# A change to a kernel

A Trainium2 kernel in Tile. Each change is traced through the code before it is run; then its result is given, and at the end why.

## The inputs

From the reference program:

~~~python
D_MODEL = 1024
BATCH = 1
SEQ = 1024
DEPTH = 1
HEAD_DIM = 64
HEADS_PER_GROUP = 4
DILATED_GROUPS = ((128, 1), (512, 4), (2048, 16))
N_GROUPS = len(DILATED_GROUPS)
N_ATTN_HEADS = N_GROUPS * HEADS_PER_GROUP
ATTN_WIDTH = N_ATTN_HEADS * HEAD_DIM
ATTN_OUT_WIDTH = HEADS_PER_GROUP * HEAD_DIM
ROT_DIM = HEAD_DIM // 4
ROPE_THETA = 500000.0
BLOCK = 128
POOL_WINDOWS = (2, 4, 8, 16)
POOL_GROUP_WIDTH = 128
POOL_WIDTH = len(POOL_WINDOWS) * POOL_GROUP_WIDTH
N_BRANCHES = 2
IN_WIDTH = 3 * ATTN_WIDTH + POOL_WIDTH + N_BRANCHES * D_MODEL
D_FF = 2816
RMS_EPS = 1e-6
kernel_name = "hybrid_dilated_attn_pool_macaron_block"
_drawn_inputs = setup_inputs
def setup_inputs(seed: int = 0) -> dict:
    key = jax.random.key(seed)
    ks = jax.random.split(key, 20)
    f32 = jnp.float32
    def nrm(k, shape, fan_in):
        return jax.random.normal(k, shape, f32) * (fan_in ** -0.5)
    def gain(k, shape):
        return 1.0 + 0.02 * jax.random.normal(k, shape, f32)
    L = DEPTH
    return {
        "x": jax.random.normal(ks[0], (BATCH, SEQ, D_MODEL), f32),
        "ffn1_norm": gain(ks[1], (L, D_MODEL)),
        "ffn1_w1": nrm(ks[2], (L, D_MODEL, D_FF), D_MODEL),
        "ffn1_w3": nrm(ks[3], (L, D_MODEL, D_FF), D_MODEL),
        "ffn1_w2": nrm(ks[4], (L, D_FF, D_MODEL), D_FF),
        "mix_norm": gain(ks[5], (L, D_MODEL)),
        "w_in": nrm(ks[6], (L, D_MODEL, IN_WIDTH), D_MODEL),
        "w_branch_attn": nrm(ks[7], (L, ATTN_OUT_WIDTH, D_MODEL), ATTN_OUT_WIDTH),
        "w_branch_pool": nrm(ks[8], (L, POOL_WIDTH, D_MODEL), POOL_WIDTH),
        "pool_w": nrm(ks[9], (L, len(POOL_WINDOWS), POOL_GROUP_WIDTH, POOL_GROUP_WIDTH), POOL_GROUP_WIDTH),
        "pool_scale": gain(ks[10], (L, POOL_WIDTH)),
        "w_out": nrm(ks[11], (L, D_MODEL, D_MODEL), D_MODEL),
        "ffn2_norm": gain(ks[12], (L, D_MODEL)),
        "ffn2_w1": nrm(ks[13], (L, D_MODEL, D_FF), D_MODEL),
        "ffn2_w3": nrm(ks[14], (L, D_MODEL, D_FF), D_MODEL),
        "ffn2_w2": nrm(ks[15], (L, D_FF, D_MODEL), D_FF),
        "final_norm": gain(ks[16], (D_MODEL,)),
    }
def setup_inputs(seed=0):
    import zlib
    import numpy as np
    out = dict(_drawn_inputs(seed))
    spreads = {}
    factors = {'ffn1_norm': 6.117,
     'mix_norm': 5.766,
     'pool_scale': 17.093,
     'ffn2_norm': 24.269,
     'final_norm': 8.19}
    for name, (base, spread) in spreads.items():
        noise = np.random.default_rng([zlib.crc32(name.encode()), seed]).standard_normal(out[name].shape)
        drawn = base * np.exp(spread * noise) if base else spread * noise
        out[name] = __import__('jax').numpy.asarray(drawn.astype(out[name].dtype))
    for name, factor in factors.items():
        out[name] = (out[name] * factor).astype(out[name].dtype)
    return out
~~~

## The kernel

This version passes the check below. Parts that the changes do not touch are left out, as marked.

~~~python
import math
from contextlib import ExitStack
import numpy as np
import concourse.bass as bass
import concourse.tile as tile
from concourse import mybir
from concourse._compat import with_exitstack
F32 = mybir.dt.float32
F32R = mybir.dt.float32r
AF = mybir.ActivationFunctionType
OP = mybir.AluOpType
AX = mybir.AxisListType
P = 128
S = 1024
D = 1024
NT = S // P
KT = D // P
# ... lines 18 to 20 left out
HALF = 512
HD = 64
# ... lines 23 to 36 left out
class Stream:
    def __init__(self, nc, pool):
        self.nc, self.pool = nc, pool
        self.pieces, self.tiles = [], {}
        self.depth = self.n_loaded = self.n_used = self.n_back = self.end = 0
        self.apart, self.n_apart, self.places = set(), 0, 0
# ... lines 43 to 73 left out
PAIRS = [slice(j, min(j + 2, NPAIR)) for j in range(0, NPAIR, 2)]
APART = (13, 14, 22, 23, 37, 38)
class Product:
    def __init__(self, left, right, loads, drops, to):
        self.left, self.right, self.loads, self.drops, self.to = left, right, loads, drops, to
DOWN = [
    Product(2, ((0, 1), (1, 1), OP.subtract), [(0, 1), (1, 1)], [(0, 1)], [((0, 1), 1), ((1, 1), 1)]),
    Product(4, ((1, 1),), [], [], [((0, 0), -1), ((0, 1), 1)]),
    Product(0, ((0, 0), (1, 1), OP.add), [(0, 0)], [(1, 1)], [((0, 0), 1), ((1, 1), 1)]),
    Product(3, ((1, 0), (0, 0), OP.subtract), [(1, 0)], [(0, 0)], [((0, 0), 1), ((1, 0), 1)]),
# ... lines 84 to 127 left out
):
    nc = tc.nc
    ve, ac, gp, pe = nc.vector, nc.scalar, nc.gpsimd, nc.tensor
# ... lines 131 to 133 left out
    keep = ctx.enter_context(sbuf("keep", "right"))
# ... lines 135 to 140 left out
        return keep.tile([P, 1024], F32, tag="tmp", bufs=TMP_BUFS, name=name)
    def row(name):
        return keep.tile([P, 1024], F32, tag="raw", bufs=RAW_BUFS, name=name)
    def h_tile(name):
        return keep.tile([P, D], F32, tag="h", bufs=NT, name=name)
# ... lines 146 to 153 left out
    h_dram = [[dram.tile([P, D], F32, name=f"h{i}_dram{t}") for t in range(NT)] for i in range(2)]
    def load_gain(src, name):
        t = keep.tile([P, D], F32, tag="gain", bufs=1, name=f"gain_{name}")
# ... lines 157 to 165 left out
        by = w2.rearrange("(j o p) c -> o p j c", o=2, p=P)
# ... lines 167 to 209 left out
    def inverse(t):
        st = inv[t]
        ve.tensor_scalar(st[:, 0:1], st[:, 0:1], 1.0 / D, EPS, op0=OP.mult, op1=OP.add)
        gp.tensor_tensor(st[:, 1:2], st[:, 0:1], mhalf, op=OP.pow)
# ... lines 214 to 217 left out
    def norm_rows(t, gain, name, alloc=row):
# ... lines 219 to 223 left out
    SUMS = ("t4", "b22", "b11", "t2", "b21", "t3", "t1")
    LOWS, HIGHS = slice(0, HALF), slice(HALF, S)
# ... lines 226 to 230 left out
    class Sevens:
        def __init__(self, name, X, fw, fs=None):
            self.name, self.X, self.fw, self.fs = name, X, fw, fs or fw
            self.n_lo = 0
            self.terms = (0, 1, 2)
            self.led = {}
        def half_tile(self, tag, n):
            return self.fs.tile([P, HALF], F32, tag=tag, bufs=4, name=f"{tag}_{self.name}{n}")
        def split(self, src, n, eng=None):
# ... lines 240 to 242 left out
            eng = eng or (ve if self.n_lo % 3 == 0 else gp)
            eng.tensor_tensor(w[:, 1], src, w[:, 0].bitcast(F32), op=OP.subtract)
            return w
        def product(self, p, w, x, start=True):
            hi, lo = self.X[x]
            order = [(k, q) for q in self.terms for k in range(4)]
            for n, (k, q) in enumerate(order):
                r = slice(k * P, (k + 1) * P)
                a, b = three((w[:, 0, r], w[:, 1, r]), (hi[:, k, :], lo[:, k, :]))[q]
                pe.matmul(p, a, b, start=(start and n == 0), stop=(n == 11), skip_group_check=not start)
    ORDER = (1, 6, 2, 7, 5, 4, 3)
    class Quad:
        def __init__(self, sv, n):
            self.sv, self.n = sv, n
            self.a = []
            self.bank, self.w, self.src = {}, {}, {}
            self.s1 = None
# ... lines 260 to 262 left out
        def operand(self, m, eng=None):
            self.summed(m)
            self.w[m] = self.sv.split(self.src.pop(m), f"{self.n}{m}", eng)
        def summed(self, m, whole=True, eng=ve):
# ... lines 267 to 272 left out
            n, half_tile = self.n, self.sv.half_tile
            if m == 1:
                src = a11
            elif m == 2:
                src = a12
            elif m == 4:
                src = a22
            elif m == 6:
                if self.s1 is None:
                    self.s1 = half_tile("s", f"{n}1")
                    ve.tensor_tensor(self.s1, a21, a22, op=OP.add)
                if not whole:
                    return
                self.s2 = half_tile("s", f"{n}2")
                eng.tensor_tensor(self.s2, self.s1, a11, op=OP.subtract)
                src = self.s2
            elif m == 7:
                src = half_tile("s", f"{n}3")
                ve.tensor_tensor(src, a11, a21, op=OP.subtract)
            elif m == 5:
                src = self.s1
            else:
                src = half_tile("s", f"{n}4")
                ve.tensor_tensor(src, a12, self.s2, op=OP.subtract)
            self.src[m] = src
        def run(self, m, back=True):
            if m not in self.w:
                self.operand(m)
            w, n = self.w.pop(m), self.n
            x = {1: "b11", 2: "b21", 3: "b22", 4: "t4", 5: "t1", 6: "t2", 7: "t3"}[m]
            key = {1: "x", 2: "x", 5: "v", 3: "v"}.get(m, m)
            first = key not in self.bank
            if first:
                self.bank[key] = bank("mm" if key in ("x", "v") else "acc", f"u_{self.sv.name}{n}{m}")
            self.sv.product(self.bank[key], w, x, start=first)
            if m == 3 and back:
                raws.back(2)
            return self.bank[key]
    class Rows:
        def __init__(self, X, what, src, t, tag="acc", p=None, eng=ac):
            q = t % 4
            self.hi, self.lo = (v[:, :, q * P:(q + 1) * P] for v in X[what])
            p = self.flat = bank(tag, f"x_{what}_{t}") if p is None else p
            self.p = p.rearrange("p (k q) -> p k q", k=4)
            for k in range(4):
                pe.transpose(self.p[:, k, :], src[:, k * P:(k + 1) * P], ident)
            if eng is ac:
                ac.activation(self.hi, self.p, AF.Copy)
            else:
                eng.tensor_copy(self.hi, self.p)
        def lower(self):
            ve.tensor_tensor(self.lo, self.p, self.hi.bitcast(F32), op=OP.subtract)
# ... lines 325 to 334 stand in the diff
    class Entry:
        def __init__(self, sv, todo, low, more):
            self.sv, self.todo, self.low, self.more = sv, todo, low, more
            self.banks = {}
        def operand(self, i):
            if i < len(self.todo):
                self.todo[i][0].operand(self.todo[i][1], gp)
        def out(self, i):
            self.todo[i][2](self.todo[i][1], self.banks.pop(i))
        def product(self, i):
            self.banks[i] = self.todo[i][0].run(self.todo[i][1])
        def run(self, high, after, first=0):
            X = self.sv.X
# ... lines 348 to 354 stand in the diff
                ve.tensor_tensor(t2, s.flat, t1, op=OP.subtract)
# ... lines 356 to 427 stand in the diff
            self.sv, self.j, self.sums = sv, j, sums
            self.place_of = [h_tile if spare else tmp, h_tile if early else tmp]
            self.u2 = (lambda n: h_tile(f"u2_{n}")[:, :HALF]) if spare else (lambda n: sv.half_tile("u", n))
            self.y = []
            self.A, self.B = Quad(sv, f"{j}a"), Quad(sv, f"{j}b")
            self.u = {}
            self.led = sv.led.get(j)
            self.order = ORDER if self.led is None else (2, *(m for m in ORDER if m not in (1, 2)))
        def place(self, row, cols):
            while len(self.y) <= row:
                self.y.append(self.place_of[len(self.y)](f"y_{self.sv.name}{self.j}_{len(self.y)}"))
            return self.y[row][:, cols]
        def fetch_a(self):
            if self.led is not None:
                nc.sync.dma_start(self.place(0, slice(HALF, S)), self.led[0])
        def fetch_b(self):
            if self.led is not None:
                self.u[2] = self.u2(f"{self.j}2")
                nc.sync.dma_start(self.u[2], self.led[1])
        def a(self, m):
            self.a_out(m, self.A.run(m))
        def b(self, m):
            self.b_out(m, self.B.run(m))
        def a_out(self, m, p):
            lows, highs = slice(0, HALF), slice(HALF, S)
            u2 = self.place(0, highs)
            if m == 1:
                ac.activation(u2, p, AF.Copy)
            elif m == 6:
                ve.tensor_tensor(u2, p, u2, op=OP.add)
            elif m == 2:
                c = self.place(0, lows)
                if self.led is not None:
                    ve.tensor_tensor(c, p, u2, op=OP.add)
                    p = c
                ac.activation(c, p, AF.Silu)
            elif m == 7:
                ve.tensor_tensor(self.place(1, lows), p, u2, op=OP.add)
            elif m == 5:
                c22 = self.place(1, highs)
                ve.tensor_tensor(c22, p, self.place(1, lows), op=OP.add)
                ac.activation(c22, c22, AF.Silu)
            elif m == 4:
                u3 = self.place(1, lows)
                ve.scalar_tensor_tensor(u3, p, -1.0, u3, op0=OP.mult, op1=OP.add)
                ac.activation(u3, u3, AF.Silu)
            else:
                ve.tensor_tensor(u2, p, u2, op=OP.add)
                ac.activation(u2, u2, AF.Silu)
        def b_out(self, m, p):
            lows, highs = slice(0, HALF), slice(HALF, S)
# ... lines 479 to 484 left out
            elif m == 2:
                c = self.place(0, lows)
                if self.led is not None:
                    u[3] = self.sv.half_tile("u", f"{j}3")
# ... lines 489 to 491 left out
            elif m == 7:
                if 3 not in u:
                    u[3] = self.sv.half_tile("u", f"{j}3")
                ve.tensor_tensor(u[3], p, u[2], op=OP.add)
            elif m == 5:
                c = self.sv.half_tile("u", f"{j}4")
# ... lines 498 to 511 left out
        def parts(self, place=None, apart=False):
# ... lines 513 to 517 left out
            both = (place or row)(f"gb_{self.sv.name}{j}")
# ... lines 519 to 524 left out
            e = both[:, lows] if place else self.sv.half_tile("u", f"{j}5")
            sums = ((6, a12, a12, a22, OP.subtract), (5, a21, a21, a11, OP.subtract), (0, e, a11, a22, OP.add))
# ... lines 527 to 533 left out
    def up(sv, sums, between, name, room, begun):
        with tc.manual_schedule():
# ... lines 536 to 538 left out
            then = Pair(sv, len(begun), sums)
            ahead = [(w, m) for _, w, m, _ in items] + [(then.A, m) for m in ORDER[:2]]
            parts, res = [], []
            for k, (q, w, m, out) in enumerate(items):
# ... lines 543 to 545 left out
                ahead[k + 2][0].operand(ahead[k + 2][1])
                res.append(w.run(m))
                if m == last:
                    raws.depth = 6 if q is not begun[-1] else 4
                if k > 0:
# ... lines 551 to 554 left out
                    if p is not q:
# ... lines 556 to 562 left out
        for j in range(len(begun), NPAIR - 1):
            q, then = then or Pair(sv, j, sums), None
# ... lines 565 to 571 left out
            if j + 1 in sv.led:
                then = Pair(sv, j + 1, sums)
# ... lines 574 to 576 left out
            if j == NPAIR - 2:
                end = Pair(sv, NPAIR - 1, sums)
                for m in ORDER[:2]:
                    end.A.operand(m)
# ... lines 581 to 583 left out
        d = Down(name, sums, sv.half_tile, end)
        with tc.manual_schedule():
# ... lines 586 to 588 left out
            for k, (w, m, out) in enumerate(items):
                if k + 2 < n:
                    items[k + 2][0].operand(items[k + 2][1])
# ... lines 592 to 614 left out
    class Down:
        def __init__(self, name, sums, half_tile, pair):
            self.name, self.sums, self.half_tile = name, sums, half_tile
            self.parts = pair.parts(self.place)
            self.steps = [(m, s) for m in range(len(DOWN)) for s in range(len(PAIRS))]
            self.held, self.g, self.ops, self.banks = {}, {}, {}, {}
            self.n_lo = 0
            self.last_shared = len(self.steps) - (2 if name == "f1" else len(PAIRS))
            self.right, self.apart = {}, set()
            downs.append(self)
            raws.places = 0
# ... lines 626 to 638 left out
        def split(self, side, srcs, n):
# ... lines 640 to 644 left out
            eng = gp if self.n_lo % 4 == 0 and 1 < n < self.last_shared else ve
            at = 0
            for src in srcs:
# ... lines 648 to 650 left out
                for q in range(n if eng is gp else 1):
                    o = slice(q, q + 1) if eng is gp else slice(0, n)
                    d = slice(at + o.start, at + o.stop)
                    eng.tensor_tensor(lo[:, d], src[:, o], hi[:, d].bitcast(F32), op=OP.subtract)
                at += n
            return hi, lo
        def sums_w(self, i):
# ... lines 658 to 668 left out
            for a in range(self.size(i)):
                t = self.half_tile("s", f"w{i}_{a}").rearrange("p (a c) -> p a c", a=1)
# ... lines 671 to 684 left out
        def multiply(self, i, t):
            m, s = self.steps[i]
            if m not in self.banks:
                self.banks[m] = [bank(("mm", "acc")[m % 2], f"d_{self.name}{m}_{q}") for q in range(4)]
            (a, w), size = self.ops[i], self.size(i)
            ts = slice(t * P, (t + 1) * P)
            for j in range(size):
                first, last = s == 0 and j == 0, s == len(PAIRS) - 1 and j == size - 1
                for q, (l, r) in enumerate(three(tuple(v[:, j, ts] for v in a), tuple(v[:, j, :] for v in w))):
                    pe.matmul(self.banks[m][t], l, r, start=(first and q == 0), stop=(last and q == 2))
# ... lines 695 to 698 left out
        def run(self, pool, after, tick=None):
            def half_tile(tag, n):
                return pool.tile([P, HALF], F32, tag=tag, bufs=4, name=f"{tag}_{self.name}{n}")
            self.half_tile = half_tile
            n = len(self.steps)
            done = []
            for i, (m, s) in enumerate(self.steps):
# ... lines 706 to 714 left out
                ahead = tick is None and m == len(DOWN) - 1 and i + 2 < n
# ... lines 716 to 723 left out
                if m == len(DOWN) - 1 and tick is None:
# ... lines 725 to 736 left out
                if tick is not None:
# ... lines 738 to 746 left out
    X = sums_of_x(scope.enter_context(sbuf("x1")), "f1", SUMS)
    for t in range(NT):
# ... lines 749 to 752 left out
    gain_row = keep.tile([P, D], F32, tag="gain", bufs=1, name="gain_ffn1")
# ... lines 754 to 757 left out
    square = X["t1"][0][:, 0:2, :].rearrange("p k c -> p (k c)")
# ... lines 759 to 761 left out
    def load_all():
        def features(kk):
            nc.sync.dma_start(led_x[kk], x_t[0, kk])
        def weight(q):
            nc.sync.dma_start(led_in[q // 2][:, q % 2], (w1a, w3a)[q % 2][2 * LED[q // 2]][:, LOWS])
# ... lines 767 to 786 left out
    def pre_run(sv, todo, first, low):
        return Entry(sv, [(*((q.A, m, q.a_out), (q.B, m, q.b_out))[k],) for q, m in todo for k in range(2)], low,
                     lambda n, part=0: first.A.summed(6, part > 1, gp) if part else first.A.operand((6, 7)[n]))
    def begin_up1():
        load_all()
        idle = bank("mm", "idle")
# ... lines 793 to 799 left out
        def gains(b):
            return spread(bank("acc", f"gain{b}"), [gain1[:, k:k + 1] for k in range(4 * b, 4 * b + 4)])
        def gain_copy(b):
            ac.activation(gain_row[:, (LOWS, HIGHS)[b]], g[b], AF.Copy)
        r = {}
        def rows(t, what, c, tag="acc", eng=ac):
            r[t] = Rows(X, what, h[t][:, c], t, tag, eng=eng)
        def first_scaled(t):
            ve.scalar_tensor_tensor(h[t][:, LOWS], h[t][:, LOWS], inv[t][:, 1:2], g[0], op0=OP.mult, op1=OP.mult)
        xhi, xlo = X["t4"]
        kept = [sv1.half_tile("s", f"led{q}") for q in range(4)]
        means = sv1.half_tile("u", "means")
        led_w, led_p = {}, {}
        def led_high(k, eng=ac):
            if eng is ac:
# ... lines 815 to 817 left out
        def led_low(k):
            ve.scalar_tensor_tensor(xlo[:, k], led_x[k // 2][:, k % 2], gain1[:, k:k + 1], xhi[:, k].bitcast(F32),
                                    op0=OP.mult, op1=OP.subtract)
# ... lines 821 to 825 left out
        def led_rest(q, c):
            w, src = led_w[q], led_in[q // 2][:, q % 2]
            gp.tensor_tensor(w[:, 1, c], src[:, c], w[:, 0, c].bitcast(F32), op=OP.subtract)
        FRONT, BACK, WHOLE = slice(0, 2 * P), slice(2 * P, HALF), slice(0, HALF)
        count = {}
        def led_run(q, ks, terms):
            w = led_w[q]
            if q not in led_p:
                led_p[q] = bank("mm", f"u_led{q}")
# ... lines 835 to 881 left out
        rows(0, "b11", LOWS)
# ... lines 883 to 886 left out
        r[0].lower()
        inverse(2)
        led_run(2, range(4), (0, 1))
        rows(1, "b11", LOWS, "acc", ve)
# ... lines 891 to 897 left out
        r[1].lower()
        first_scaled(3)
        entry.operand(0)
        r[0].keep(h[0][:, LOWS])
        rows(2, "b11", LOWS)
        r[1].keep(h[1][:, LOWS])
        r[2].lower()
        led_run(3, range(4), (1,))
        rows(3, "b11", LOWS, "mm")
        p = spread(bank("acc", "means"), [inv[t][:, 1:2] for t in range(4)])
        led_run(3, range(4), (2,))
        r[3].lower()
        sv1.terms = (0, 2, 1)
        entry.product(0)
        sv1.terms = (0, 1, 2)
        ac.activation(means, p, AF.Copy)
        entry.operand(1)
        led_scaled(2)
        for t in (2, 3):
            r[t].keep(h[t][:, LOWS])
        for t in (0, 1):
            scaled_part(t, HIGHS, gain_row)
            rows(t, "b21", HIGHS)
        led_scaled(3)
        for t in (2, 3):
            scaled_part(t, HIGHS, gain_row)
        entry.product(1)
        entry.operand(2)
        entry.out(0)
        for t in (2, 3):
            rows(t, "b21", HIGHS)
        for t in (0, 1):
            r[t].lower()
        squares(4, square2)
        entry.operand(3)
        inverse(4)
        r[2].lower()
        entry.product(2)
        entry.out(1)
        r[3].lower()
        entry.operand(4)
        squares(5, square2)
        for t in range(4):
            r[t].keep(h[t][:, HIGHS])
        entry.product(3)
        entry.out(2)
        entry.operand(5)
# ... lines 945 to 953 left out
        def after(t):
            if t + 2 < NT:
# ... lines 956 to 970 left out
    def load_residual():
        for t in range(NT):
# ... lines 973 to 979 left out
    with sbuf("up1", "right") as fp:
        sv1 = Sevens("f1", X, fp)
# ... lines 982 to 1002 left out
    class Mix:
        def __init__(self, sv, q):
            self.kind, self.g, self.hp = MIX[q]
            self.q = q
            self.quad = Quad(sv, f"m{q}")
            self.order = self.g if self.kind in ("qk", "v") else 0
            self.y, self.then = [], None
# ... lines 1010 to 1015 left out
        def out(self, m, p):
            p = from_bank(self.order, p)
            gate = self.kind == "gate"
            if m == 1:
                ac.activation(self.place(0, 1), p, AF.Copy)
            elif m == 6:
                u2 = self.place(0, 1)
                ve.tensor_tensor(u2, p, u2, op=OP.add)
            elif m == 2:
                ac.activation(self.place(0, 0), p, AF.Sigmoid if gate else AF.Copy)
            elif m == 7:
                ve.tensor_tensor(self.place(1, 0), p, self.place(0, 1), op=OP.add)
            else:
                if m == 5:
                    c = self.place(1, 1)
                    ve.tensor_tensor(c, p, self.place(1, 0), op=OP.add)
                elif m == 4:
                    c = self.place(1, 0)
                    ve.scalar_tensor_tensor(c, p, -1.0, c, op0=OP.mult, op1=OP.add)
                else:
                    c = self.place(0, 1)
                    ve.tensor_tensor(c, p, c, op=OP.add)
                if gate:
                    self.then = c
        def activate(self):
            if self.then is not None:
# ... lines 1042 to 1052 left out
        def rotate(self):
# ... lines 1054 to 1060 left out
            places = [qk_dram[u][:, :, :16, c].rearrange("a h r c -> (a h) r c") for c in (LOWS, HIGHS)]
# ... lines 1062 to 1076 left out
        def turn(self):
            yield 1
            for hp in range(HPAIRS):
                u = hp * GROUPS + self.g
                parts = [keep.tile([P, S], F32R, tag="h", bufs=NT, name=f"v{u}_{part}") for part in range(2)]
                for b in range(2):
                    p = bank("acc", f"tv{u}_{b}")
# ... lines 1084 to 1088 left out
                    ve.tensor_tensor(lo, p, hi.bitcast(F32), op=OP.subtract)
# ... lines 1090 to 1093 left out
        def window(self):
            yield 1
            for a in range(2):
# ... lines 1097 to 1111 left out
                ve.scalar_tensor_tensor(src[:, w:], src[:, w:], 1.0 / w, y[:, w:], op0=OP.mult, op1=OP.subtract)
                ve.tensor_tensor(src[:, :w], st[:, :w], y[:, :w], op=OP.subtract)
                yield 1
                hi, lo = part_tile(f"pd{g}_hi"), part_tile(f"pd{g}_lo")
                for c in (LOWS, HIGHS):
                    ac.activation(hi[:, c], src[:, c], AF.Copy)
                    ve.tensor_tensor(lo[:, c], src[:, c], hi[:, c].bitcast(F32), op=OP.subtract)
# ... lines 1119 to 1121 left out
                for c in (LOWS, HIGHS):
                    p = bank("acc", f"pm{g}_{len(ps)}")
# ... lines 1124 to 1127 left out
                    ve.scalar_tensor_tensor(lo[:, c], p, psc[:, g:g + 1], hi[:, c].bitcast(F32),
                                            op0=OP.mult, op1=OP.subtract)
# ... lines 1130 to 1139 left out
        tables[g] = keep.tile([P, 4, 2, P], F32, tag="gain", bufs=1, name=f"table{g}_in")
# ... lines 1141 to 1144 left out
    def split_late(i):
# ... lines 1146 to 1150 left out
        if op is None:
            hi = keep.tile([P, 1024], F32R, tag="tmp", bufs=TMP_BUFS, name=f"late_hi{i}")[:, :n]
        else:
            hi = flat[1].bitcast(F32R)
            for c in (LOWS, HIGHS):
# ... lines 1156 to 1158 left out
        for c in range(0, n, HALF):
            c = slice(c, min(c + HALF, n))
            ac.activation(hi[:, c], w[:, c], AF.Copy)
            gp.tensor_tensor(lo[:, c], w[:, c], hi[:, c].bitcast(F32), op=OP.subtract)
# ... lines 1163 to 1174 left out
    def split_ring(u, n):
        hi, lo, y = ring[u][n // 2]
        c = (LOWS, HIGHS)[n % 2]
        ac.activation(hi[:, c], y[:, c], AF.Copy)
        gp.tensor_tensor(lo[:, c], y[:, c], hi[:, c].bitcast(F32), op=OP.subtract)
    def first_ring():
        load_ring(0, lambda dt, n: keep.tile([P, S], dt, tag="h", bufs=NT, name=n))
# ... lines 1182 to 1185 left out
    def part_tile(name):
        return keep.tile([P, S], F32R, tag="h", bufs=NT, name=name)
    def row_part(name):
        return keep.tile([P, S], F32R, tag="raw", bufs=RAW_BUFS, name=name)
# ... lines 1190 to 1211 left out
    def mix_operand(k, part=0):
        if k < len(items):
# ... lines 1214 to 1216 left out
            if part:
                mixes[q].quad.summed(m, part > 1, gp)
            else:
                mixes[q].quad.operand(m, None if k > 1 else gp)
    entry = Entry(svm, [(q.quad, m, q.out) for j in (0, 2) for m in (1, 2) for q in mixes[j:j + 2]], h[:4],
                  mix_operand)
    with sbuf("steps1", "right") as pool:
# ... lines 1224 to 1227 left out
        def load_rope():
            given.append(own_row("rope")[:, :768])
            nc.sync.dma_start(given[0].rearrange("p (i c) -> p i c", i=GROUPS * NT), c_rope)
        def reorder():
            given.append(own_row("turn")[:, :768])
            src, dst = (v.rearrange("p (b x) -> p b x", b=2 * GROUPS) for v in given)
            gp.tensor_copy(dst.rearrange("p b (c q) -> p b c q", c=16), src.rearrange("p b (q c) -> p b c q", c=16))
        def make_tables(tag):
            tab = own_row("table")[:, :768]
            for c, n in ((0, 4), (4, 2)):
                p = bank(tag, f"table_{c}")
                for j in range(n):
                    pe.transpose(p[:, j * P:(j + 1) * P], given[1][:, (c + j) * P:(c + j + 1) * P], ident)
                ac.activation(tab[:, c * P:(c + n) * P], p[:, :n * P], AF.Copy)
            nc.sync.dma_start(table_dram.rearrange("b m p -> m b p"), tab.rearrange("p (b c) -> p b c", c=P))
        def rows_first(t, tag):
            rs = [Rows(X_mix, "b11", h[t][:, LOWS], t, tag), Rows(X_mix, "b21", h[t][:, HIGHS], t, tag)]
            for r in rs:
                r.lower()
            for r, c in zip(rs, (LOWS, HIGHS)):
                r.keep(h[t][:, c])
        def after1(m, t):
            if m == len(DOWN) - 3:
                nc.sync.dma_start(h_dram[0][t], h[t])
                squares(t, own_row(f"square{t}"))
            elif m == len(DOWN) - 1:
                nc.sync.dma_start(h_dram[0][4 + t], h[4 + t])
                if t < 3:
                    rows_y[4 + t] = tmp(f"hn_mix{4 + t}")
                    squares(4 + t, rows_y[4 + t])
                if 0 < t < 3:
                    inverse(3 + t)
        def scale_in_place(t):
            scaled(t, h[t], gains_of[0])
        tasks = {
            4: [(load_rope,), (load_small,)],
            9: [(reorder,)],
            10: [(make_tables, "mm")],
            31: [(inverse, 0)],
            32: [(inverse, 1), (scale_in_place, 0)],
            33: [(inverse, 2), (scale_in_place, 1), (rows_first, 0, "mm")],
            34: [(inverse, 3), (scale_in_place, 2), (rows_first, 1, "mm")],
            35: [(rows_first, 2, "mm")],
            36: [(scale_in_place, 3)],
            37: [(rows_first, 3, "acc")],
            39: [(entry.operand, 0), (entry.operand, 1)],
        }
        def tick(i):
            for f, *args in tasks.get(i, ()):
                f(*args)
        raws.load()
        with tc.manual_schedule():
            down.run(pool, after1, tick)
    dstack.close()
    X_mix.update(sums_of_x(xstack.enter_context(sbuf("xt")), "mix", ("t2",)))
    X_mix.update(sums_of_x(mstack.enter_context(sbuf("xb")), "mix", ("b22", "t3", "t1", "t4")))
    def high_mix(t, part):
        if part == 0:
            if t > 5:
                inverse(t)
            return
# ... lines 1289 to 1295 stand in the diff
        entry.run(high_mix, after_mix)
        later, results = [], {}
        load_table(0)
        for k in range(len(items) + 4):
            if k - 1 in results and items[k - 1][1] in (1, 5):
                mixes[items[k - 1][0]].out(items[k - 1][1], results.pop(k - 1))
            mix_operand(k + 2)
            if k + 3 < len(items) and items[k + 3][1] in (7, 4):
                mix_operand(k + 3, 2)
            if k - 2 in range(len(items)):
                mixes[items[k - 2][0]].activate()
            if k < len(items):
                q, m = items[k]
                results[k] = mixes[q].quad.run(m)
                if m == 7 and 0 < q <= len(LATE):
                    later.append([k + 1, split_late(q - 1)])
            if k - 1 in results:
                q, m = items[k - 1]
                mixes[q].out(m, results.pop(k - 1))
                if m == 3:
                    later.append([k, mixes[q].finish(), mixes[q].kind])
            for job in list(later):
                if job[0] <= k and not (job[-1] == "pool" and k < len(items) and items[k][1] == 5):
                    wait = next(job[1], 0)
                    job[0] = k + wait
                    if not wait:
                        later.remove(job)
            if k == 7 * 6:
                load_pool_w()
            if k == 7 * 12:
                tables.clear()
                mask = keep.tile([P, 384], F32, tag="gain", bufs=1, name="mask")
                nc.sync.dma_start(mask, c_mask)
            if k == len(items) - 12:
                later.append([k, first_ring()])
            if k == len(items) - 6:
                load_branch(0)
                load_pool(2, "b11", 0)
                load_pool(3, "b11", 1)
            if k == len(items) - 5:
                load_pool(0, "t2", 0)
                load_pool(1, "t2", 1)
            if k == len(items) - 4:
                load_gate(0)
                load_values(0, row_part)
        ac.activation(warm, mhalf, AF.Exp)
    assert not later
    mstack.close()
    mix_stack.close()
    left_b = ExitStack()
    sums_o = left_b.enter_context(sbuf("sums_o"))
    ep = left_b.enter_context(sbuf("weights"))
# ... lines 1348 to 1363 left out
    def first_w_o():
        x, y, how = DOWN[0].right
        for st in range(2):
# ... lines 1367 to 1370 left out
            for q in range(2):
                gp.tensor_tensor(a[:, q], a[:, q], b[:, q], op=how)
                yield
            for q in range(2):
                ac.activation(w[:, 0, q], a[:, q], AF.Copy)
                gp.tensor_tensor(w[:, 1, q], a[:, q], w[:, 0, q].bitcast(F32), op=OP.subtract)
# ... lines 1377 to 1380 left out
    def split_whole(i, eng):
        w, src = w_o_tile(i), w_o_in.pop(i)
        ac.activation(w[:, 0], src, AF.Copy)
        for q in range(2 if eng is gp else 1):
            c = slice(q, q + 1) if eng is gp else slice(0, 2)
            eng.tensor_tensor(w[:, 1, c], src[:, c], w[:, 0, c].bitcast(F32), op=OP.subtract)
    open_w_o()
    rings = right_b.enter_context(sbuf("rings", "right"))
    slots = [(hp, g, i) for hp in range(HPAIRS) for g in ((0, 1, 2), (1, 2, 0))[hp] for i in range(NT)]
# ... lines 1390 to 1395 left out
    def ring_place(n):
# ... lines 1397 to 1399 left out
        def place(dt, name):
            t = places.pop(0)
            return t if dt is F32R else t.bitcast(F32)
        return place
    stats = [att_small.tile([P, GROUPS, NT, 4], F32, name=f"stats{hp}") for hp in range(HPAIRS)]
    own_stats = {}
    st_dram = [[dram.tile([S, 4], F32, name=f"st{hp}_{g}") for g in range(GROUPS)] for hp in range(HPAIRS)]
    def by_token(g, d, v):
        if g == 0:
            return [(d.rearrange("(i p) c -> p i c", p=P), v)]
        if g == 2:
            return [(d.rearrange("(p i) c -> p i c", i=NT), v)]
        by = d.rearrange("(b p r) c -> b p r c", b=2, r=4)
# ... lines 1413 to 1420 left out
    def make_factors(hp, eng):
        st = stats[hp]
        m, l = st[:, :, :, 0:2], st[:, :, :, 2:4]
        top = att_small.tile([P, 1, NT, 2], F32, name=f"top{hp}")
        w = att_small.tile([P, GROUPS, NT, 2], F32, name=f"w{hp}")
        f = att_small.tile([P, GROUPS, NT, 2], F32, name=f"f{hp}")
        every = [P, GROUPS, NT, 2]
        ve.tensor_tensor(top[:, 0], m[:, 0], m[:, 1], op=OP.min)
        ve.tensor_tensor(top[:, 0], top[:, 0], m[:, 2], op=OP.min)
        eng.tensor_tensor(w, top.to_broadcast(every), m, op=OP.subtract)
# ... lines 1431 to 1438 left out
        f_of[hp] = sums_o.tile([P, GROUPS, NT * 2, HD], F32, tag="f", bufs=1, name=f"f_of{hp}")
        for g in range(GROUPS):
            src = f[:, g].rearrange("p i a -> p (i a)")[:, :, None].to_broadcast([P, NT * 2, HD])
            if hp == 0:
                gp.tensor_copy(f_of[hp][:, g], src)
# ... lines 1444 to 1448 left out
    def factor_rows(hp, g, half):
        p = bank("mm", f"fa{hp}_{g}_{half}")
# ... lines 1451 to 1455 left out
    def blocks(g, i):
        return 1 if tokens(g, i)[2] is None else 2
    T = {}
    def scores(q):
        banks = [bank("mm", f"s{q}_{a}") for a in range(2)]
        for s in (2 * q, 2 * q + 1):
# ... lines 1462 to 1467 left out
            for j, (l, r) in enumerate(three((qhi, qlo), (khi, klo))):
                for a in range(2):
                    rows = slice(a * HD, (a + 1) * HD)
                    pe.matmul(ps[a], l[rows, i * P:(i + 1) * P], r[rows, ks], start=(j == 0), stop=(j == 2))
            T[s] = {"s": ps}
    def masked(s):
# ... lines 1474 to 1480 left out
        else:
            if i == 0:
                own_stats[hp, g] = att_small.tile([P, NT, 4], F32, name=f"own_stats{hp}_{g}")
# ... lines 1484 to 1490 left out
    def exponents(s):
# ... lines 1492 to 1497 left out
        if i == NT - 1:
# ... lines 1499 to 1503 left out
    def trans_p(q):
        tiles, n = pair(q)
        banks = [bank("acc", f"tp{q}_{j}") for j in range(-(-n // HALF))]
# ... lines 1507 to 1515 left out
    def split_p(q):
        tiles, n = pair(q)
# ... lines 1518 to 1523 left out
        for p, c0, w in todo:
            ve.tensor_tensor(lo[:, c0:c0 + w], p, hi[:, c0:c0 + w].bitcast(F32), op=OP.subtract)
# ... lines 1526 to 1528 left out
    def values(q, tag="acc"):
        both = outs[q] = bank(tag, f"o{q}")
        for s in (2 * q, 2 * q + 1):
# ... lines 1532 to 1542 left out
            if i == NT - 1:
                del v_of[hp * GROUPS + g]
    own, outs = {}, {}
    def gather(q):
# ... lines 1547 to 1556 left out
        else:
            o = o.rearrange("p (c i) -> p i c", i=NT)[:, i:i + 2]
# ... lines 1559 to 1562 left out
    def combine(hp, half, adds, lower):
        c = (LOWS, HIGHS)[half]
# ... lines 1565 to 1574 left out
        lower.tensor_tensor(lo, o[2], hi.bitcast(F32), op=OP.subtract)
# ... lines 1576 to 1578 left out
    def branch(n):
# ... lines 1580 to 1582 left out
        p = bank("acc", f"yp{n}")
# ... lines 1584 to 1632 left out
    def merge(k):
# ... lines 1634 to 1636 left out
        p = bank("mm", f"ya{k}")
# ... lines 1638 to 1648 left out
        gp.tensor_tensor(merged[half, d % 2][:, d // 2], t[:, 0], t[:, 1], op=OP.add)
# ... lines 1650 to 1654 left out
    def house(s):
        u, i = divmod(s, NT)
# ... lines 1657 to 1664 left out
        if N - 32 <= s < N - 13:
            advance(first)
        if s in (N - 6, N - 5, N - 4):
            load_ya(s - N + 6)
    first = first_w_o()
    with tc.manual_schedule():
# ... lines 1671 to 1674 left out
        factors = [make_factors(hp, eng) for hp, eng in enumerate((gp, ve))]
        combines = [[combine(hp, half, adds, lower) for half in range(2)]
                    for hp, (adds, lower) in enumerate((((gp, gp), gp), ((gp, ve), ve)))]
        splits = {}
        for q in range(N // 2):
# ... lines 1680 to 1699 left out
            u, i = divmod(q, NT // 2)
# ... lines 1701 to 1727 left out
        values(q - 2, "mm")
# ... lines 1729 to 1734 left out
        values(q - 1, "mm")
# ... lines 1736 to 1749 left out
    assert next(fill, None) is None
# ... lines 1751 to 1771 left out
    LEFT = {
        0: ((0, 0), (1, 1), OP.add), 1: ((1, 0), (1, 1), OP.add), 2: ((0, 0),), 3: ((1, 1),),
        4: ((0, 0), (0, 1), OP.add), 5: ((1, 0), (0, 0), OP.subtract), 6: ((0, 1), (1, 1), OP.subtract),
# ... lines 1775 to 1780 left out
    def sum_o(i):
# ... lines 1782 to 1785 left out
        if len(srcs) > 1:
            lefts[i] = scratch(f"o_sum{i}").rearrange("p (a c) -> p a c", a=2)
            for q in range(2):
                gp.tensor_tensor(lefts[i][:, q], srcs[0][:, q], srcs[1][:, q], op=left[2])
# ... lines 1790 to 1794 left out
    def lo_o(i):
        hi, lo = ops[i]
        ve.tensor_tensor(lo, lefts.pop(i), hi.bitcast(F32), op=OP.subtract)
    def split_o(i):
        if i == 0:
            ops[i] = o_parts(i)
            (hi, lo), src = ops[i], lefts.pop(i)
            for q in range(2):
                ac.activation(hi[:, q], src[:, q], AF.Copy)
                ve.tensor_tensor(lo[:, q], src[:, q], hi[:, q].bitcast(F32), op=OP.subtract)
# ... lines 1805 to 1807 left out
    def multiply_o(i, t):
        m, st = divmod(i, 2)
        if m not in banks:
            banks[m] = [bank(("acc", "mm")[m % 2], f"wo{m}_{q}") for q in range(4)]
# ... lines 1812 to 1830 left out
    def rows_first2(t):
        return [Rows(X2, "b11", h[t][:, LOWS], t), Rows(X2, "b21", h[t][:, HIGHS], t)]
    def scaled2(t):
        scaled(t, h[t] if t < 4 else rows_y[t], gain2)
    def lower(t, rs):
        for r in rs:
            r.lower()
        for r, c in zip(rs, (LOWS, HIGHS)):
            r.keep(h[t][:, c])
    with tc.manual_schedule():
# ... lines 1841 to 1865 left out
        for t in range(4, NT):
# ... lines 1867 to 1891 left out
        lo_o(STEPS - 2)
        inverse(1)
        scaled2(0)
        inverse(2)
        scaled2(1)
        inverse(3)
        scaled2(2)
        step_o(STEPS - 4)
        raws.end = len(raws.pieces)
        raws.depth = 4
        raws.load()
        r = [rows_first2(t) for t in range(2)]
        step_o(STEPS - 3, range(2))
        lower(0, r[0])
        hi_o(STEPS - 1)
        scaled2(3)
        lower(1, r[1])
        lo_o(STEPS - 1)
        r.append(rows_first2(2))
        step_o(STEPS - 3, range(2, 4))
        lower(2, r[2])
        r.append(rows_first2(3))
        adds_o(m - 1, range(2))
        lower(3, r[3])
        adds_o(m - 1, range(2, 4))
        entry2.operand(0)
        entry2.operand(1)
        for t in range(4):
            for i in (STEPS - 2, STEPS - 1):
                multiply_o(i, t)
            add_o(m, t)
            nc.sync.dma_start(h_dram[1][4 + t], h[4 + t])
            if t < 3:
                rows_y[4 + t] = tmp(f"hn_f2_{4 + t}")
                squares(4 + t, rows_y[4 + t])
            if t > 0:
                inverse(3 + t)
            if t == 2:
                scaled2(4)
        wo.close()
        m1.close()
        sv2.fs = fs.enter_context(sbuf("fs2", "right"))
        X2.update(sums_of_x(x2.enter_context(sbuf("x2b")), "f2", ("t2", "t3", "t1", "t4", "b22")))
        raws.depth = 5
        raws.load()
        def high2(t, part):
            if part == 0:
                if t > 6:
                    inverse(t)
                return
            if t > 4:
# ... lines 1943 to 1949 stand in the diff
    raws.depth = 6
    raws.load()
    def load_residual2():
        for t in range(NT):
            h[t] = h_tile(f"h{t}_last")
            nc.scalar.dma_start(h[t], h_dram[1][t])
        gains_of.append(load_gain(final_norm, "final"))
    down = up(sv2, sums, load_residual2, "f2", room2, pairs)
    fs.close()
    raws.depth = RAW_BUFS
    final_gain = gains_of[1]
    def own_row(n):
        return pool.tile([P, D], F32, tag="row", bufs=2, name=n)
    ends = {}
    def low_half(t):
        y, st = h_tile(f"n4_{t}"), small.tile([P, 4], F32, tag="nlast", name=f"nst_last{t}")
        ac.activation(y[:, LOWS], h[t][:, LOWS], AF.Square, scale=D ** -0.5, accum_out=st[:, 0:1])
        ends[t] = y, st
        if t == 7:
            with_gain(5)
            with_gain(6)
    def with_gain(t):
        y = ends[t][0]
        ve.tensor_tensor(y[:, LOWS], h[t][:, LOWS], final_gain[:, LOWS], op=OP.mult)
    def high_half(t):
        y, st = ends[t]
        ac.activation(y[:, HIGHS], h[t][:, HIGHS], AF.Square, scale=D ** -0.5, accum_out=st[:, 2:3])
    def power(t):
        y, st = ends[t]
        ve.scalar_tensor_tensor(st[:, 1:2], st[:, 2:3], EPS, st[:, 0:1], op0=OP.add, op1=OP.add)
        gp.tensor_tensor(st[:, 3:4], st[:, 1:2], mhalf, op=OP.pow)
    def send_out(t):
        y, st = ends[t]
        rows = slice(t * P, (t + 1) * P)
        ve.scalar_tensor_tensor(y[:, HIGHS], h[t][:, HIGHS], st[:, 3:4], final_gain[:, HIGHS],
                                op0=OP.mult, op1=OP.mult)
        nc.sync.dma_start(out[rows, HIGHS], y[:, HIGHS])
        if t > 4:
            ac.activation(y[:, LOWS], y[:, LOWS], AF.Copy, scale=st[:, 3:4])
            nc.scalar.dma_start(out[rows, LOWS], y[:, LOWS])
    def send_low(t):
        y, st = ends[t]
        rows = slice(t * P, (t + 1) * P)
        ve.scalar_tensor_tensor(y[:, LOWS], h[t][:, LOWS], st[:, 3:4], final_gain[:, LOWS],
                                op0=OP.mult, op1=OP.mult)
        nc.sync.dma_start(out[rows, LOWS], y[:, LOWS])
    def after2(m, t):
        if m == len(DOWN) - 3:
            rows = slice(t * P, (t + 1) * P)
            nc.sync.dma_start(out[rows, :], norm_rows(t, final_gain, "n4", own_row))
        elif m == len(DOWN) - 2:
# ... lines 2001 to 2017 left out
def _constants():
# ... lines 2019 to 2030 left out
    rope = np.zeros((P, GROUPS * NT, 32), f)
    for g in range(GROUPS):
        for i in range(NT):
            t0, step, _ = tokens(g, i)
            rope[:, g * NT + i] = table[t0 + step * np.arange(P)]
# ... lines 2036 to 2039 left out
def _by_columns(w, first, n):
    b = w[:, first:first + n * P].reshape(KT, P, n, P)
    return np.ascontiguousarray(b.transpose(2, 1, 0, 3)).reshape(n, P, KT * P)
def _layout(i):
# ... lines 2044 to 2056 left out
    for hp in range(HPAIRS):
        for g in range(GROUPS):
            c = (4 * g + 2 * hp) * HD
            cols = np.concatenate([w[:, b + c:b + c + P] for b in (0, 768, 1536)], axis=1)
            rows = cols.reshape(KT, P, 384).transpose(1, 0, 2).reshape(P, 4, 768)
            qkv.append(rows.transpose(1, 0, 2))
# ... lines 2063 to 2092 left out
~~~

## The check

Each version is built for the chip and then run in the instruction-level simulator with its race detector on. The run must end, and the outputs must be finite and agree with the reference within bounds. A version can fail by a data race, a semaphore race, a deadlock, NaN or inf, wrong values, a read of memory that it has not written, or a refusal by the build. The simulator fills memory that was never written with NaN and refuses most reads of bytes that still belong to an earlier tile. Tile gives a tile its slot at its first write; tiles of one tag take their slots in the order in which the code first writes them, while other ready work may be reordered; a deadlock over slots is found when the kernel is built.

## Change 1, to the kernel above

~~~diff
--- before.py
+++ after.py
@@ -325,10 +325,13 @@
         def keep(self, dst):
             ac.activation(dst.rearrange("p (k q) -> p k q", k=4), self.p, AF.Copy)
     class Parts:
-        def __init__(self, X, what, src, t):
+        def __init__(self, X, what, src, t, now=True):
             q = t % 4
             self.hi, self.lo = (v[:, :, q * P:(q + 1) * P] for v in X[what])
             self.src = src.rearrange("p (k q) -> p k q", k=4)
+            if now:
+                self.higher()
+        def higher(self):
             ac.activation(self.hi, self.src, AF.Copy)
         def lower(self, eng=ve):
             eng.tensor_tensor(self.lo, self.src, self.hi.bitcast(F32), op=OP.subtract)
@@ -348,7 +351,7 @@
             def scaled_rows(t):
                 return high(t, 1)
             def first_less(p12, t):
-                t1 = self.sv.half_tile("s", f"t1_{t}")
+                t1 = h[t][:, LOWS]
                 ve.tensor_tensor(t1, p12, self.low[t - 4][:, LOWS], op=OP.subtract)
                 return t1
             def second(s, t1, t2):
@@ -356,72 +359,78 @@
             def third(t2, p, t):
                 ve.tensor_tensor(p, t2, self.low[t - 4][:, LOWS], op=OP.subtract)
             def fourth(t2, t):
-                ve.tensor_tensor(t2, t2, self.low[t - 4][:, HIGHS], op=OP.subtract)
+                t4 = h[t][:, HIGHS]
+                ve.tensor_tensor(t4, t2, self.low[t - 4][:, HIGHS], op=OP.subtract)
+                return t4
             def turned(y, t):
                 p12 = bank("acc", f"x_b12_{t}")
                 for j in range(4):
                     c = slice(j * P, (j + 1) * P)
                     pe.transpose(p12[:, c], y[:, c], ident)
                 return p12
+            def turned_rows(y, t, tag="acc"):
+                return Rows(X, "b22", y[:, HIGHS], t, tag)
             y = scaled_rows(4)
+            self.operand(first + 2)
+            r4 = None
             for t in range(4, NT - 1):
                 i = first + 2 * (t - 4)
                 k = i + 1
                 self.product(i)
-                self.operand(i + 2)
                 high(t + 1, 0)
-                s = Rows(X, "b22", y[:, HIGHS], t)
+                s = turned_rows(y, t)
+                p12 = turned(y, t)
                 self.out(i)
-                p12 = turned(y, t)
+                if r4 is not None:
+                    r4.higher()
+                    r4.lower(gp)
                 t1 = first_less(p12, t)
-                r1 = Parts(X, "t1", t1, t)
                 t2 = bank("acc", f"x_t2_{t}")
                 s.lower()
                 second(s, t1, t2)
-                r1.lower(gp)
                 self.product(k)
                 y = scaled_rows(t + 1)
+                r2 = Parts(X, "t2", t2, t)
+                r1 = Parts(X, "t1", t1, t)
+                third(t2, p12, t)
+                r1.lower(gp)
                 self.operand(k + 2)
-                r2 = Parts(X, "t2", t2, t)
-                third(t2, p12, t)
+                r2.lower()
+                self.out(k)
                 r3 = Parts(X, "t3", p12, t)
-                r2.lower()
                 r3.lower()
-                self.out(k)
+                r4 = Parts(X, "t4", fourth(t2, t), t, False)
                 after(t)
-                fourth(t2, t)
-                if t < NT - 2:
-                    r4 = Parts(X, "t4", t2, t)
-                    if t > 4:
-                        self.more(0, 1)
-                    r4.lower()
+                self.operand(i + 4)
+                if t > 4:
+                    self.more(0, 1)
             t = NT - 1
             i, k = i + 2, k + 2
             self.product(i)
             p12 = turned(y, t)
-            s = Rows(X, "b22", y[:, HIGHS], t, "mm")
+            s = turned_rows(y, t, "mm")
+            r4.higher()
+            r4.lower(gp)
             t1 = first_less(p12, t)
-            r4 = Parts(X, "t4", t2, t - 1)
-            self.more(0, 2)
             t2 = bank("acc", f"x_t2_{t}")
             second(s, t1, t2)
-            r4.lower()
+            self.more(0, 2)
             r2 = Parts(X, "t2", t2, t)
             third(t2, p12, t)
+            self.more(0)
+            self.out(i)
+            r2.lower()
             r3 = Parts(X, "t3", p12, t)
-            self.more(0)
-            r2.lower()
             r3.lower()
             self.product(k)
-            self.out(i)
             r1 = Parts(X, "t1", t1, t)
+            r4 = Parts(X, "t4", fourth(t2, t), t, False)
             self.more(1)
             r1.lower()
-            fourth(t2, t)
-            r4 = Parts(X, "t4", t2, t)
+            r4.higher()
+            self.out(k)
             s.lower()
             r4.lower()
-            self.out(k)
             after(t)
     class Pair:
         def __init__(self, sv, j, sums, early=False, spare=False):
@@ -1289,7 +1298,7 @@
         scaled(t, rows_y[t], gains_of[0])
         return rows_y[t]
     def after_mix(t):
-        if t == 4:
+        if t == 5:
             rows_y[7] = tmp("hn_mix7")
             squares(7, rows_y[7])
     with tc.manual_schedule():
@@ -1943,7 +1952,7 @@
                 scaled2(t)
             return rows_y[t]
         def after_o(t):
-            if t == 4:
+            if t == 5:
                 rows_y[7] = row("hn_f2_7")
                 squares(7, rows_y[7])
         entry2.run(high2, after_o)
~~~

### Trace

1. The diff, hunk by hunk.
 - `Parts.__init__` gains `now=True`; the high copy moves into `higher()`.
 - `first_less`: t1 moves from an "s" half tile to `h[t][:, LOWS]`.
 - `fourth`: the result moves from PSUM `t2` in place to `h[t][:, HIGHS]`.
 - Loop: `operand(first + 2)` moves ahead of it; the r4 of trip t is finished in trip t+1; r1, r2, r3, `out` and `operand` are reordered; `more(0, 1)` runs for every t > 4.
 - Tail: the same reordering, with `out(i)` before `product(k)`.
 - `after_mix` and `after_o`: row 7 is taken at t == 5, in tag "tmp" (mix) and "raw" (f2).

2. Does `h[t]`, t = 4..7, still hold something that is needed? In the mix, `after1` sends `h[4 + t]` to `h_dram[0]`. In f2, `nc.sync.dma_start(h_dram[1][4 + t], h[4 + t])` does the same, and `load_residual2` reloads all eight. Both saves precede the new writes, so Tile orders them as read before write. For f1, `load_residual` loops over all NT rows, with its body left out; `r[t].keep(h[t][:, LOWS])` already destroys rows 0..3 there, so that stage cannot depend on h keeping x.

3. Is `h[t]` read as the norm source after t1 lands? Mix, trip 4: `scaled_rows(4)` precedes the loop, so h[4] is consumed. Trip 4 calls `scaled_rows(5)`, and h[5] is overwritten only in trip 5. Trip 6 calls `scaled_rows(7)`, and h[7] is overwritten in the tail. If f1 scales in place so that y is h[t] (lines left out), `turned_rows(y, t)` and `turned(y, t)` transpose both halves before `first_less`, and fourth comes later still. No reader is lost.

4. Row 7 is taken later: is it ready? `after(5)` runs `squares(7, rows_y[7])`. Trip 6 then runs `high(7, 0)`, which is `inverse(7)` (t > 5 in the mix, t > 6 in f2), and afterwards `scaled_rows(7)`. Rows 4..6 were squared earlier (`if t < 3`). Taking the slot one trip later lets rows_y[5] go as well as rows_y[4], so tag "tmp" has more room. In f2 the "raw" slot sits beside a stream held to `raws.depth = 5`; that depth rises to 6 only after the entry, when row 7 has been transposed. RAW_BUFS is left out, but the peak of stream plus one row does not rise.

5. Operand numbering in the mix, 8 items, first = 0: 0 and 1 come from `tasks[39]`, 2 before the loop. Trip 4 (i=0, k=1) makes 3 and 4; trip 5 (i=2) makes 5 and 6; trip 6 (i=4) makes 7 and 8, and 8 is stopped by `if i < len(self.todo)`. The tail takes products 6 and 7. Every operand is made once, in order. At most three are unused together (0, 1, 2 before the loop; 2, 3, 4 after trip 4). The later mix loop also calls `mix_operand(k + 2)` before running item k, so three live operands were already in use there; `up` does likewise. For f1, printed products run to 3 and operands to 5, consistent with first = 4 and new operand 6; the call itself is left out.

6. m = 1 and m = 2 share bank key "x", so out of item i must precede the product of item i+2. Each trip runs `out(i)` and `out(k)` before the next trip's `product`. The tail has `out(i)`, `product(k)`, `out(k)`, where k belongs to the other quad. The partial for m = 1 is read before m = 2 adds to it.

7. The repeated `more(0, 1)`: t = 5 and now t = 6. The second call reaches `if self.s1 is None`, finds s1 set, and returns at `if not whole`. No second "s" tile appears. Lines 267 to 272 are left out, but `more(0, 2)` already followed a first call through them.

8. PSUM banks per trip: s, p12 and t2 in "acc", allocated in the old order. t2 now ends at fourth in its own trip, where before, t = 6's t2 lasted into the tail. p12 is rewritten by `third` and read by r3 as before. `third` follows the creation of r2, and t2 itself is not altered any more, so `r2.lower()` reads the right value. The tail's s stays in "mm" across `product(i)` and `product(k)`, as it did.

9. Operand legality. GpSimd now does `r4.lower(gp)` and `r1.lower(gp)`: sources h[t], hi and lo are SBUF, and the Trainium skill's PSUM page bars GpSimd only from PSUM. The remaining lowers of PSUM sources (r2, r3, s) stay on Vector. `fourth` has one PSUM input (t2) and one SBUF input, within the same page's limit of one PSUM tensor input.

10. Are the deferred r4 values right? Trip 4's Parts holds h[4] HIGHS; trip 5 runs `r4.higher()` and `r4.lower(gp)` before r4 is rebound. Trip 6's is finished in the tail; t = 7's gets `higher` and `lower` there. X["t4"] columns 0..3 are all written. Its reader, m = 4, comes after the entry.

11. Slots of tag "h", eight buffers: h[4] now lives until r4.lower in trip 5, and h[5] until trip 6. Could a `Pair` with `spare` need an "h" slot sooner? The constructions with spare or early are left out. If the third f1 pair (items 8..11) is the spare one, `out(8)` in trip 6 finds h[4] already released, and `out(9)` follows trip 6's `r4.lower(gp)`, which releases h[5]. A spare pair first written in trip 4 would stall, but no printed line shows one. `early` concerns row 1, first written at m = 7, after the entry.

12. Weighing: values, banks and operands close. The riskiest access is `t1 = h[t][:, LOWS]`, closed by the earlier DRAM saves and by `scaled_rows(t)` one trip before. The remaining risk is a slot deadlock in tag "h", which depends on unseen Pair arguments. A pass is expected.

Verdict before the run: it passes the check (chance of passing: 75 in 100).

### Result

The version passed the check.

## Why change 1 passed

A near version deadlocked:

~~~text
DeadlockException: Deadlock detected!
Tile gain_final_14136 (needed by I-14137, InstDMACopy from kernel.py::157) is waiting for a slot of tag 'gain' of pool 'keep' (bufs=1); all of that tag's slots are held by gain_ffn2_10409.
Tile y_f20_0_11371 (needed by I-11372, InstActivation from kernel.py::464) is waiting for a slot of tag 'tmp' of pool 'keep' (bufs=3); all of that tag's slots are held by hn_f2_4_11264, hn_f2_5_11281, hn_f2_6_11300.
If the tiles on a line above must be live at the same time, raise bufs= for their tag or give some of them another tag.
  line 2098, in kernel: with tile.TileContext(nc) as tc:
~~~

From that version to this one:

~~~diff
--- before.py
+++ after.py
@@ -351,6 +351,6 @@
             def scaled_rows(t):
                 return high(t, 1)
-            def first_less(p12, y, t):
-                t1 = y[:, LOWS]
+            def first_less(p12, t):
+                t1 = h[t][:, LOWS]
                 ve.tensor_tensor(t1, p12, self.low[t - 4][:, LOWS], op=OP.subtract)
                 return t1
@@ -359,6 +359,6 @@
             def third(t2, p, t):
                 ve.tensor_tensor(p, t2, self.low[t - 4][:, LOWS], op=OP.subtract)
-            def fourth(t2, y, t):
-                t4 = y[:, HIGHS]
+            def fourth(t2, t):
+                t4 = h[t][:, HIGHS]
                 ve.tensor_tensor(t4, t2, self.low[t - 4][:, HIGHS], op=OP.subtract)
                 return t4
@@ -385,10 +385,10 @@
                     r4.higher()
                     r4.lower(gp)
-                t1 = first_less(p12, y, t)
+                t1 = first_less(p12, t)
                 t2 = bank("acc", f"x_t2_{t}")
                 s.lower()
                 second(s, t1, t2)
                 self.product(k)
-                y, rows = scaled_rows(t + 1), y
+                y = scaled_rows(t + 1)
                 r2 = Parts(X, "t2", t2, t)
                 r1 = Parts(X, "t1", t1, t)
@@ -400,5 +400,5 @@
                 r3 = Parts(X, "t3", p12, t)
                 r3.lower()
-                r4 = Parts(X, "t4", fourth(t2, rows, t), t, False)
+                r4 = Parts(X, "t4", fourth(t2, t), t, False)
                 after(t)
                 self.operand(i + 4)
@@ -412,5 +412,5 @@
             r4.higher()
             r4.lower(gp)
-            t1 = first_less(p12, y, t)
+            t1 = first_less(p12, t)
             t2 = bank("acc", f"x_t2_{t}")
             second(s, t1, t2)
@@ -425,5 +425,5 @@
             self.product(k)
             r1 = Parts(X, "t1", t1, t)
-            r4 = Parts(X, "t4", fourth(t2, y, t), t, False)
+            r4 = Parts(X, "t4", fourth(t2, t), t, False)
             self.more(1)
             r1.lower()
~~~

The fragile place is `self.out(i)` in trip 4 of the f2 entry. Its first write goes through `a_out` for m == 1 to `self.place(0, highs)`, which here takes a "tmp" slot. The message gives that tag three slots, held by hn_f2_4, hn_f2_5 and hn_f2_6.

`t1 = h[t][:, LOWS]` and `t4 = h[t][:, HIGHS]` keep it right. The last uses of `y` are then the transposes in `turned_rows(y, t)` and `turned(y, t)`, both written before `self.out(i)`. Row 4's slot can be released.

The near version put t1 and t4 into `y`. hn_f2_4 then stayed live through `Parts(X, "t1", t1, t)` and into the next trip's `r4.higher()`. Those Scalar copies come after out(0)'s Scalar copy inside `tc.manual_schedule()`. The message shows y_f20_0, needed by InstActivation I-11372, waiting on exactly these three rows. The gain_final line is likely a consequence: gain_ffn2 is still needed to scale later rows.

The deciding rule, a slot staying held until its tile's last access, comes from the message and Tile's slot handling. The near version produced no program, so nothing reaches a chip.

The trace in hindsight. One clause is false, without effect on the verdict: step 8 has the tail's `s` stay in "mm" across `product(i)` and `product(k)`, but in both versions `s` is made after `self.product(i)`, so it spans only `product(k)`. Steps 2 and 3 came closest to deciding it: `h[t]` is saved or consumed before t1 and t4 land there, and the transposes finish with `y` first. The real "tmp" risk, out(0) needing a slot while three rows hold all of them, was not traced; step 4 weighed that tag only for row 7. Recounts agree: operands 3 to 8 over three trips, eight mix items, `more(0, 1)` at t = 5 and 6. Steps 2, 5, 7 and 11 rested partly on left-out lines; step 11's `spare` pair was a guess. The pass settles its doubt about a build deadlock in tag "h".

To carry over. When a change reuses a pooled row as scratch, find the row's new accesses and check whether, inside `tc.manual_schedule()`, an earlier instruction on the engine of any of them first writes a tile of the same tag while all its slots are held.
